# A change to a kernel

A Trainium2 kernel in raw Bass. Each change is traced through the code before it is run; then its result is given, and at the end why.

## The inputs

From the reference program:

~~~python
D_MODEL = 1024
BATCH = 1
SEQ = 256
DEPTH = 2
DEC_BATCH = 1
DEC_SEQ = 64
PAST_LEN = 256
CHUNK = 64
Q_BLOCK = 128
EPS = 1e-6
NEG_INF = -1e30
H_A = 4
DK_A = 32
DV_A = 64
GLA_RANK = 16
GLA_TAU = 16.0
H_D = 4
DK_D = 64
DV_D = 128
H_R = 4
DK_R = 64
DV_R = 64
ROPE_BASE = 10000.0
D_FF = 2816
W_GLA = H_A * DV_A
W_DIFF = H_D * DV_D
W_RET = H_R * DV_R
D_MIX = W_GLA + W_DIFF + W_RET
IN_SPLITS = (GLA_RANK, H_A * DK_A, H_A * DK_A, W_GLA, W_GLA,
             2 * H_D * DK_D, 2 * H_D * DK_D, W_DIFF,
             H_R * DK_R, H_R * DK_R, W_RET, W_RET)
D_IN = 3344
kernel_name = 'hymba_gla_diff_retention_macaron_step'
_drawn_inputs = setup_inputs
def setup_inputs(seed: int = 0) -> dict:
    key = jax.random.key(seed)
    ks = jax.random.split(key, 24)
    f32 = jnp.float32
    def nrm(k, shape, scale):
        return jax.random.normal(k, shape, f32) * scale
    def gain(k, shape):
        return 1.0 + 0.05 * jax.random.normal(k, shape, f32)
    return {
        'x_prompt': nrm(ks[0], (BATCH, SEQ, D_MODEL), 1.0),
        'x_sample': nrm(ks[1], (DEC_BATCH, DEC_SEQ, D_MODEL), 1.0),
        'cache_diff_k': nrm(ks[2], (DEPTH, DEC_BATCH, PAST_LEN, H_D, 2 * DK_D), 1.0),
        'cache_diff_v': nrm(ks[3], (DEPTH, DEC_BATCH, PAST_LEN, H_D, DV_D), 1.0),
        'state_gla': nrm(ks[4], (DEPTH, DEC_BATCH, H_A, DK_A, DV_A), 1.0),
        'state_ret': nrm(ks[5], (DEPTH, DEC_BATCH, H_R, DK_R, DV_R), 1.0),
        'ffn1_norm_pre': gain(ks[6], (DEPTH, D_MODEL)),
        'ffn1_w_up': nrm(ks[7], (DEPTH, D_MODEL, 2 * D_FF), D_MODEL ** -0.5),
        'ffn1_w_down': nrm(ks[8], (DEPTH, D_FF, D_MODEL), D_FF ** -0.5),
        'ffn1_norm_post': gain(ks[9], (DEPTH, D_MODEL)),
        'mix_norm_pre': gain(ks[10], (DEPTH, D_MODEL)),
        'w_in': nrm(ks[11], (DEPTH, D_MODEL, D_IN), D_MODEL ** -0.5),
        'w_gla_a2': nrm(ks[12], (DEPTH, GLA_RANK, H_A * DK_A), GLA_RANK ** -0.5),
        'b_gla_a': nrm(ks[13], (DEPTH, H_A * DK_A), 0.1),
        'gla_norm': gain(ks[14], (DEPTH, H_A, DV_A)),
        'diff_lambda': nrm(ks[15], (DEPTH, 4, DK_D), 0.1),
        'diff_subln': gain(ks[16], (DEPTH, DV_D)),
        'ret_norm': gain(ks[17], (DEPTH, H_R, DV_R)),
        'w_out': nrm(ks[18], (DEPTH, D_MIX, D_MODEL), D_MIX ** -0.5),
        'mix_norm_post': gain(ks[19], (DEPTH, D_MODEL)),
        'ffn2_norm_pre': gain(ks[20], (DEPTH, D_MODEL)),
        'ffn2_w_up': nrm(ks[21], (DEPTH, D_MODEL, 2 * D_FF), D_MODEL ** -0.5),
        'ffn2_w_down': nrm(ks[22], (DEPTH, D_FF, D_MODEL), D_FF ** -0.5),
        'ffn2_norm_post': gain(ks[23], (DEPTH, D_MODEL)),
    }
def setup_inputs(seed=0):
    import zlib
    import numpy as np
    out = dict(_drawn_inputs(seed))
    spreads = {}
    factors = {'diff_lambda': 3.473}
    for name, (base, spread) in spreads.items():
        noise = np.random.default_rng([zlib.crc32(name.encode()), seed]).standard_normal(out[name].shape)
        drawn = base * np.exp(spread * noise) if base else spread * noise
        out[name] = jnp.asarray(drawn.astype(out[name].dtype))
    for name, factor in factors.items():
        out[name] = (out[name] * factor).astype(out[name].dtype)
    return out
~~~

## The kernel

This version passes the check below. Parts that the changes do not touch are left out, as marked.

~~~python
from contextlib import ExitStack
import numpy as np
import concourse.bass as bass
from concourse import mybir
F32 = mybir.dt.float32
F32R = mybir.dt.float32r
U8 = mybir.dt.uint8
ACT = mybir.ActivationFunctionType
ALU = mybir.AluOpType
AX = mybir.AxisListType
P = 128
DEPTH, D, D_FF, D_IN = 2, 1024, 2816, 3344
T_P, T_S, PAST = 256, 64, 256
T = T_P + T_S
KD = D // P
KF = D_FF // P
TOK = (0, 128, 192)
EPS = 1e-6
RANK, H, DK_A, DV_A, DK_D, DV_D, DK_R, DV_R = 16, 4, 32, 64, 64, 128, 64, 64
# ... lines 20 to 25 left out
N_UP, N_DOWN, N_MIX, N_OUT = 2 * KF, 3 * KD, 27, KD
U_F1, U_MIX = 0, N_UP + N_DOWN
U_OUT = U_MIX + N_MIX
# ... lines 29 to 45 left out
LEVELS = (128, 64, 32, 16, 8, 4, 2, 1, 0)
SPLITS = DKK + DV + (GV, GV + 1, RV, RV + 1)
ATT = [(h, b) for h in range(H) for b in range(3)]
KEYS = (1, 2, 3)
BIAS_AT = (0, 128, 384)
OPENING = 4
PIECES = 8
G_BANK = tuple(v if v < OPENING + 2 else (v - OPENING - 2) % 3 for v in range(N_MIX))
G_PRIOR = tuple(max([w for w in range(v) if G_BANK[w] == G_BANK[v]], default=None) for v in range(N_MIX))
def tile_steps(v, *cuts):
    at = (0,) + cuts + (KD,)
# ... lines 57 to 67 stand in the diff
       ("part", 14, 5, 8)]
    + [("tok", 0), ("att_s", 0)] + P8[15][:1] + [("tok", 4)] + P8[15][1:]
    + [("att_s", 1), ("att_a", 0), ("ret_s", 1)] + P8[16]
    + [("ret_state",), ("att_t", 0), ("att_s", 2), ("att_a", 1)] + P8[17][:1] + [("att_o", 0), ("ret_o", 0)] + P8[17][1:]
    + [("att_t", 1), ("att_s", 3), ("att_a", 2), ("ret_o", 1)] + P8[18][:1] + [("att_o", 1), ("ret_mu", 0)] + P8[18][1:]
    + [("att_t", 2), ("att_s", 4), ("att_a", 3), ("ret_mu", 1)] + P8[19][:1] + [("att_o", 2), ("tok", 1)] + P8[19][1:]
    + [("att_t", 3), ("tok", 5), ("att_s", 5), ("att_a", 4)] + P8[20][:1] + [("att_o", 3)] + P8[20][1:]
# ... lines 75 to 84 stand in the diff
       ("out", 4), ("out", 5), ("out", 6), ("out", 7)]
)
def milestones():
    pe, act, dve, pool = [], [], [], []
    for kind, *arg in SCHEDULE:
        n = arg[0] if arg else None
        if kind == "past":
            pe.append(f"kct{n}")
            act.append(f"kct{n}")
        elif kind in ("tok", "ret_kt"):
# ... lines 95 to 119 left out
        elif kind in ("gla_state", "ret_state"):
            pe.append(kind)
            dve.append(kind)
        elif kind in ("gla_o", "rot", "ret_s", "ret_o"):
# ... lines 124 to 145 left out
        elif kind == "stat":
            pe.append(f"ms_{n}")
        elif kind == "root":
            act.append(f"sqrt_{n}")
            dve.append(f"inv_{n}")
        elif kind == "gates":
            act.append("gates")
        elif kind == "spread":
            pe.append(f"spread{n}")
            dve.append(f"head{n}")
# ... lines 156 to 163 stand in the diff
    def add(name, a):
        at[name] = (sum(x.shape[1] for x in parts), a.shape[1])
        parts.append(a.astype(np.float32))
    r = np.arange(P)
    add("ident", np.eye(P))
    add("ones", np.ones((P, 1)))
    add("eps", np.full((P, 1), EPS))
    lam = 0.8 - 0.6 * np.exp(-0.3 * np.arange(DEPTH))
    add("lam", np.tile(np.concatenate([lam, 1.0 - lam])[None, :], (P, 1)))
    add("mean64", np.kron(np.eye(2), np.ones((64, 64))) / 64.0)
    add("head128", np.ones((P, 1)) / 128.0)
    rot = np.zeros((P, P))
# ... lines 176 to 209 left out
    add("mean", mean.reshape(P, -1))
    add("fold", r[:, None] % T_S == np.arange(T_S)[None, :])
    add("pick", pick.reshape(P, -1))
    masks, half = [], r // 64
    for c in LEVELS[2:]:
# ... lines 215 to 221 stand in the diff
    with ctx:
        def sb(name, shape, dt=F32):
            return ctx.enter_context(nc.sbuf_tensor(name, shape, dt))
# ... lines 225 to 227 left out
        raw = [sb(f"raw{s}", [P, KD * P]) for s in range(SLOTS)]
        w_h = [sb(f"w_h{s}", [P, KD * P], F32R) for s in range(SLOTS)]
        w_l = [nc.alloc_sbuf_tensor_at(f"w_l{s}", [P, KD * P], F32R, offset=raw0 + s * 4 * KD * P) for s in range(SLOTS)]
        x = sb("x", [P, KD, T])
        y = sb("y", [P, KD, T])
        NCONST = sum(n for _, n in table_at.values())
        FIRST = table_at["rot"][0]
        N_PAR = 16 * 10
# ... lines 236 to 242 stand in the diff
        gains = [par[:, l, 0:6 * KD].rearrange("p (a k) -> p a k", a=6) for l in range(DEPTH)]
        smalls = [par[:, l, 6 * KD:PARAMS] for l in range(DEPTH)]
        rs = sb("rs", [P, T])
        var = sb("var", [P, 4])
        inv = sb("inv", [P, 4])
        ssum = sb("ssum", [P, T])
        ssum_x = sb("ssum_x", [P, T])
        sq_2 = sb("sq_2", [P, 2 * T])
# ... lines 251 to 288 left out
        scores = place("scores", [P, H, 4, P])
        probs = place("probs", [P, 2, 4 * P])
        near = probs[:, :, :].rearrange("p s c -> p (s c)")[:, 0:H * 3 * 64].rearrange("p (h c) -> p h c", h=H)
# ... lines 292 to 294 left out
        decay = place("decay", [P, T])
# ... lines 296 to 313 left out
        ps = ctx.enter_context(nc.psum_tensor("ps", [P, 8, 512], F32))
        ps_g, ps_m = ps[:, 0:4, :], ps[:, 4:8, :]
        ps_stat, ps_rs = ps[:, 6, :], ps[:, 7, :]
        x_out = const[:, table_at["cos"][0]:table_at["cos"][0] + 3 * D].rearrange("p (i c) -> p i c", i=3)
        def half(i, hf):
            return i, slice(hf * 512, hf * 512 + 512)
        def slot(l, u):
            return (l * UNITS + u) % SLOTS
# ... lines 322 to 328 left out
        masks_loaded = sem("masks_loaded")
# ... lines 330 to 333 left out
        x_new = sem("x_new")
        y_norm = sem("y_norm")
        xn_hi, xn_lo = sem("xn_hi"), sem("xn_lo")
# ... lines 337 to 356 left out
        mem_set = sem("scores_zeroed")
# ... lines 358 to 365 left out
        def after(e, l, who, name):
            e.wait_ge(mix[who], l * len(MILESTONES[who]) + place_of[who][name])
# ... lines 368 to 372 left out
        def _(sp):
# ... lines 374 to 392 left out
            sp.dma_start(x_in[:, 0:2, :], ins["x_prompt"][0].rearrange("(i p) c -> p i c", p=P)).then_inc(x_loaded, 16)
            sp.dma_start(x_in[0:64, 2, :], ins["x_prompt"][0, TOK[2]:T_P, :]).then_inc(x_loaded, 16)
            sp.dma_start(x_in[64:128, 2, :], ins["x_sample"][0]).then_inc(x_loaded, 16)
# ... lines 396 to 418 left out
        def hi(act, l, u, i=0):
            if u >= UNITS:
                l, u = l + 1, u - UNITS
            if l < DEPTH:
                s, cols = slot(l, u), blocks_of(u) * P
                act.wait_ge(raw_in[s], 16 * i + landed(l, u))
                act.activation(w_h[s][:, 0:cols], raw[s][:, 0:cols], ACT.Copy).then_inc(w_hi, 1)
        def lo(dve, l, u, i=0):
            if u >= UNITS:
                l, u = l + 1, u - UNITS
            if l < DEPTH:
                s, cols = slot(l, u), blocks_of(u) * P
                dve.wait_ge(w_hi, 6 * i + (l * UNITS + u + 1))
                dve.tensor_tensor(w_l[s][:, 0:cols], raw[s][:, 0:cols], w_h[s][:, 0:cols], ALU.subtract).then_inc(w_lo, 1)
# ... lines 433 to 439 stand in the diff
                for k in range(5, KD):
                    pool.wait_ge(sq_x, (l * 3 + n) * KD + k + 1)
                    if k > 5:
                        pool.wait_ge(x_add, (l * 3 + n) * 2 + k - 5)
                    i = pool.tensor_tensor(ssum_x[:, :], y[:, 4, :] if k == 5 else ssum_x[:, :], y[:, k, :], ALU.add)
                    i.then_inc(x_add if k < KD - 1 else x_sum_hi, 1)
            def dist(l, n):
                c = LEVELS[n]
# ... lines 448 to 455 left out
            def qk(l, n):
# ... lines 457 to 461 left out
                mark("pool", pool.tensor_tensor(qk_w[n % 2][:, :, cols], z[:, GQ:GQ + 2, cols], w.broadcast_to([P, 2, w.shape[2]]),
                                                ALU.mult), f"qk{n}")
            for v in range(2):
                lo(pool, 0, v)
            for l in range(DEPTH):
                sum_x(l, 0)
                if l == 0:
                    for i in range(PIECES):
                        pool.wait_ge(w_used, SLOTS + 8 + 5 * i)
                        a, b = FIRST + i * (NCONST - FIRST) // PIECES, FIRST + (i + 1) * (NCONST - FIRST) // PIECES
# ... lines 472 to 478 stand in the diff
                               ).then_inc(past_in, 16)
                pool.dma_start(vc[:, :, :], ins["cache_diff_v"][bass.ds(l, 1), 0].rearrange("a (i p) h d -> p (a i) (h d)", p=P)
                               ).then_inc(past_in, 16)
                pool.dma_start(s0_a[:, :], ins["state_gla"][bass.ds(l, 1), 0].rearrange("a h d v -> (a h d) v")
                               ).then_inc(past_in, 16)
                pool.dma_start(s0_r[:, :, :], ins["state_ret"][bass.ds(l, 1), 0].rearrange("a (j h) d v -> (a h d) j v", j=2)
# ... lines 485 to 490 stand in the diff
                        dist(l, 0)
                        dist(l, 1)
# ... lines 493 to 500 stand in the diff
                            dist(l, n + 2)
                    elif kind == "gla_state":
# ... lines 503 to 507 left out
                    elif kind == "tok" and n == 7:
                        after(pool, l, "act", "tok7")
# ... lines 510 to 527 left out
            for hf in range(2):
                r, c = half(2, hf)
                pool.wait_ge(y_scaled, hf + 1)
                pool.tensor_tensor(x_out[:, r, c], x_out[:, r, c], x_in[:, r, c], ALU.add).then_inc(y_last, 1)
# ... lines 532 to 534 left out
        def _(pe):
# ... lines 536 to 541 left out
            def tile_part(s, bank, k0, k1, order=range(KD), xh=xn_h, xl=xn_l):
                for i in range(k0, k1):
                    k = order[i]
                    mm = product(ps[:, bank, 0:T], s, k, xh[:, k, :], xl[:, k, :], i == 0, i == KD - 1)
                if k1 == KD:
                    mm.then_inc(w_used, 1)
            def opening_step(l, u0, n, i, order=range(KD), xh=xn_h, xl=xn_l):
                pe.wait_ge(xn_lo, (l * 4 + n) * KD + i + 1)
                for t in range(OPENING):
                    if i == 0:
# ... lines 552 to 561 stand in the diff
            def stat_y(l, m):
                pe.wait_ge(y_acc, (l * 3 + m + 1) * (KD - 1) + 2)
                for i in range(3):
                    pe.matmul(ps_stat[:, i:i + 1], ssum[:, TOK[i]:TOK[i] + P], C("ones")[:, 0:1], start=i == 0, stop=False,
                              skip_group_check=True)
                pe.wait_ge(y_sq, (l * 3 + m + 1) * KD)
                for i in range(3):
                    mm = pe.matmul(ps_stat[:, i:i + 1], sq[1][:, TOK[i]:TOK[i] + P], C("ones")[:, 0:1], start=False, stop=True,
                                   skip_group_check=True)
                mm.then_inc(ss_mm, 1)
            def spread(l, m):
# ... lines 573 to 580 left out
            def ffn(l, u0, g0, norm, n, m):
                def up_pair(i, q, free):
                    pe.wait_ge(w_lo, 6 * i + (l * UNITS + u0 + 2 * q + 2))
# ... lines 584 to 628 left out
            for k in range(KD):
                if k >= 3:
                    pe.wait_ge(x_new, k - 2)
# ... lines 632 to 639 left out
            def heads_out(bank, j, sc, v_tok, s0, q0):
# ... lines 641 to 644 left out
                for h in pair:
                    pe.matmul(out(h)[:, 0:256], v(h, 0), s(h)[:, 256:512], start=True, stop=False, skip_group_check=True)
# ... lines 647 to 653 stand in the diff
            def shared_free(l, kind, n=""):
                i = SHARED.index((kind, n))
                if i:
                    who, name = READER[SHARED[i - 1][0]]
                    after(pe, l, who, f"{name}{SHARED[i - 1][1]}")
                else:
                    pe.wait_ge(evac, l * GROUPS + G_MIX + OPENING)
            def mixer_step(l, kind, n):
                bank3 = ps[:, 3, :]
                if kind == "past":
                    pe.wait_ge(past_in, (l + 1) * 64)
                    pe.wait_ge(evac, l * GROUPS + G_MIX + OPENING + n + 1)
# ... lines 666 to 710 left out
                elif kind == "gla_state":
# ... lines 712 to 715 left out
                    mark("pe", pe.matmul(ps[:, 4, 256:512], gk_tok[64:128, 2, :], gv_tok[64:128, 2, :], start=True, stop=True,
                                         skip_group_check=True), "gla_state")
# ... lines 718 to 729 left out
                elif kind == "ret_s":
# ... lines 731 to 734 left out
                    for at, w, si, ti, st in ((256, 256, 0, 0, True), (0, 128, P, P, False), (128, 128, TOK[2], TOK[2], False)):
                        for hh, bank in ((0, 3), (1, 7)):
                            r = half_rows(hh)
                            mm = pe.matmul(ps[:, bank, at:at + w], k[r, si:si + P], q[r, ti:ti + w], start=st, stop=at == 128,
                                           skip_group_check=True)
# ... lines 740 to 746 left out
                elif kind == "ret_state":
# ... lines 748 to 750 left out
                    for j in range(2):
                        c = slice(j * P, (j + 1) * P)
                        for i in range(2):
                            pe.matmul(bank3[:, 2 * j * P:(2 * j + 1) * P], rk_tok[:, i, c], rv_tok[:, i, c], start=i == 0, stop=i == 1,
                                      skip_group_check=True)
# ... lines 756 to 767 left out
                elif kind == "att_s":
# ... lines 769 to 776 left out
                    else:
                        for at, w in ((0, PAST), (PAST, P)):
                            for m in range(2):
                                r = half_rows(m)
                                kk = z[r, DKK[h], TOK[2]:T] if at else kc_t[r, h, :]
                                mm = pe.matmul(ps[r, 4, at:at + w], z[r, DQ[h], T_P:T], kk, start=True, stop=True,
                                               skip_group_check=True)
# ... lines 784 to 794 left out
                elif kind == "att_o":
                    h, b = ATT[n]
                    after(pe, l, "act", f"att_t{n}")
                    if b == 0:
                        after(pe, l, "act", f"tok{4 + h}")
                        after(pe, l, *(("act", f"att_o{n - 1}") if h else ("dve", "ret_s1")))
                    for kt in range(KEYS[b]):
                        v = vc[:, kt, h * P:(h + 1) * P] if b == 2 and kt < 2 else dv_tok[:, kt, h, :]
                        o, w = (slice(b * P, (b + 1) * P), P) if b < 2 else (slice(T_P, T), T_S)
                        mm = pe.matmul(ps[:, 7, o], v, probs_t[:, kt, 0:w], start=b == 0, stop=kt == b, skip_group_check=True)
# ... lines 805 to 813 stand in the diff
                            mm = pe.matmul(bank3[0:44, 0:T], C("mean")[:, 44 * q:44 * q + 44], z[:, q, :], start=q == rows[0],
                                           stop=q == rows[-1])
                    else:
                        for i in range(3):
                            mm = pe.matmul(ps[:, STAT_BANK[n], T + i:T + i + 1], z[:, STAT_OF[n], TOK[i]:TOK[i] + P], C("head128"), start=True, stop=True,
                                           skip_group_check=True)
                    mark("pe", mm, f"ms_{n}")
                elif kind == "spread":
# ... lines 822 to 827 left out
                    else:
                        for i in range(3):
                            mm = pe.matmul(ps[:, bank, TOK[i]:TOK[i] + P], inv_h[:, n - 4, i:i + 1].broadcast_to([P, P]), C("ident"),
                                           start=True, stop=True)
                    mark("pe", mm, f"spread{n}")
# ... lines 833 to 839 stand in the diff
                opening(l, U_MIX, 1, 1)
                pe.wait_ge(tables_loaded, PIECES * 16)
                pe.wait_ge(pick_loaded, 16)
                for kind, *arg in SCHEDULE:
                    if kind == "part":
                        v, k0, k1 = arg
                        if k0 == 0:
                            pe.wait_ge(w_lo, l * UNITS + U_MIX + v + 1)
# ... lines 848 to 852 left out
                for v in range(OPENING, N_OUT):
                    pe.wait_ge(w_lo, l * UNITS + U_OUT + v + 1)
# ... lines 855 to 862 left out
        def _(act):
            act.dma_start(const[:, 0:FIRST], ins["tables"][:, 0:FIRST]).then_inc(x_loaded, 16)
            norms = ("ffn1_norm_pre", "ffn1_norm_post", "mix_norm_pre", "mix_norm_post", "ffn2_norm_pre", "ffn2_norm_post")
            for n, name in enumerate(norms):
                r = n * DEPTH * KD
                act.dma_start(par_in[r:r + DEPTH * KD, :], ins[name].rearrange("l (k p) -> (l k) p", p=P)).then_inc(par_loaded, 16)
            act.dma_start(par_in[ROW_B:ROW_B + DEPTH, :], ins["b_gla_a"]).then_inc(par_loaded, 16)
            act.dma_start(par_in[ROW_GLA:ROW_GLA + 2 * DEPTH, :], ins["gla_norm"].rearrange("l (j h) v -> (l j) (h v)", j=2)
                          ).then_inc(par_loaded, 16)
            act.dma_start(par_in[ROW_ATT:ROW_ATT + DEPTH, :], ins["diff_subln"]).then_inc(par_loaded, 16)
            act.dma_start(par_in[ROW_RET:ROW_RET + 2 * DEPTH, :], ins["ret_norm"].rearrange("l (j h) v -> (l j) (h v)", j=2)
                          ).then_inc(par_loaded, 16)
            act.dma_start(a2[:, :, :], ins["w_gla_a2"].rearrange("l r c -> r l c")).then_inc(lam_loaded, 16)
# ... lines 876 to 884 left out
            def root_x(l, m):
                act.wait_ge(x_stat, l * 3 + m + 1)
                act.activation(sq[0][:, :], ps_stat[:, 0:T], ACT.Sqrt, scale=1.0 / D).then_inc(x_root, 1)
            def root_y(l, m, half):
                act.wait_ge(ss_mm, l * 3 + m + 1)
                act.activation(var[:, 0:3], ps_stat[:, 0:3], ACT.Sqrt, scale=(4.0 if half else 1.0) / D).then_inc(ss_sqrt, 1)
            def pre(l, n, norm, m, u0):
                def square(k):
                    act.activation(y[:, k, :], x[:, k, :], ACT.Square).then_inc(sq_x, 1)
                for k in range(KD):
                    act.wait_ge(x_new, (l * 3 + m) * KD + k + 1)
# ... lines 896 to 962 left out
            def mixer_step(l, kind, n):
# ... lines 964 to 969 left out
                elif kind == "tok":
                    dst = dk_tok[:, :, n, :] if n < 4 else dv_tok[:, :, n - 4, :] if n < 8 else \
                        (gv_tok if n < 10 else rv_tok)[:, :, n % 2 * P:(n % 2 + 1) * P]
                    after(act, l, "pe", f"tok{n}")
                    mark("act", act.activation(dst, rows3, ACT.Copy), f"tok{n}")
                elif kind == "logit":
                    after(act, l, "pe", "logit")
                    mark("act", act.activation(wgt[0][:, :], ps[:, 7, 0:T], ACT.Abs, bias=smalls[l][:, C_BIAS:C_BIAS + 1]), "abs")
                    act.drain()
# ... lines 979 to 984 stand in the diff
                    after(act, l, "pool", f"dist{n}")
                    act.activation(w[:, :, 0:c], w[:, :, 0:c], ACT.Exp, scale=-1.0 / 16)
                    mark("act", act.activation(w[:, :, c:2 * c], w[:, :, c:2 * c], ACT.Exp, scale=1.0 / 16), f"weight{n}")
                elif kind == "level":
                    if n == 8:
                        after(act, l, "dve", "score8")
                        from_near = near.rearrange("p h (b c) -> p h b c", c=64)
                        for b in (0, 2):
                            act.activation(scores[0:64, :, b, 0:64], from_near[0:64, :, b, :], ACT.Copy)
                        mark("act", act.activation(scores[64:P, :, 0:3, 64:P], from_near[64:P, :, :, :], ACT.Copy), "placed")
                elif kind == "gla_keys":
# ... lines 996 to 999 left out
                    act.drain()
# ... lines 1001 to 1030 left out
                elif kind == "squares":
                    act.drain()
# ... lines 1033 to 1040 left out
                elif kind == "root":
                    dst, src = (root_a, bank3[0:44, 0:T]) if n == "a" else (var_h[:, STAT_OF[n] - 4, :], ps[:, STAT_BANK[n], T:T + 3])
                    after(act, l, "pe", f"ms_{n}")
                    mark("act", act.activation(dst, src, ACT.Sqrt, bias=C("eps")[0:44 if n == "a" else P, :]), f"sqrt_{n}")
                elif kind == "gates":
                    act.wait_ge(evac, l * GROUPS + G_MIX + N_MIX)
                    mark("act", act.activation(z[:, GR:GR + 4, :], z[:, GR:GR + 4, :], ACT.Silu), "gates")
                elif kind == "spread":
# ... lines 1049 to 1055 stand in the diff
            for l in range(DEPTH):
                ffn(l, U_F1, 0, 0)
                if l == 0:
# ... lines 1059 to 1074 stand in the diff
                        hi(act, l, U_F2 + 3)
                root_y(l, 1, False)
                act.wait_ge(kv_stored, (l + 1) * 64)
# ... lines 1078 to 1080 left out
            for hf in range(2):
                r, c = half(2, hf)
# ... lines 1083 to 1090 left out
        def _(dve):
            dve.sem_inc(y_acc, 2)
            for k in range(KD):
# ... lines 1094 to 1103 left out
                dve.tensor_copy(x[:, k, :], ps[:, X_IN_BANK[k % 3], 0:T]).then_inc(x_new, 1)
            dve.drain()
            def lambda_sums():
# ... lines 1107 to 1112 left out
                dve.drain()
                dve.tensor_reduce(lam_e[:, :], lam_p[:, :, :], axis=AX.X, op=ALU.add).then_inc(lam_s, 1)
            def lambda_final():
# ... lines 1116 to 1119 left out
                dve.drain()
                for l in range(DEPTH):
                    dve.tensor_tensor(smalls[l][:, C_LAM:C_LAM + 1], smalls[l][:, C_LAM:C_LAM + 1], C("lam")[:, l:l + 1], ALU.add)
                dve.drain()
# ... lines 1124 to 1126 left out
                dve.drain()
            def tile(t, k):
                return t[:, k, :] if isinstance(k, int) else t[:, bass.ds(k, 1), :].rearrange("p a t -> p (a t)")
            def split_lo(l, n, k, src, gain, at):
# ... lines 1131 to 1136 left out
                i.then_inc(xn_lo, 1)
# ... lines 1138 to 1141 left out
            def add_first(k):
                dve.tensor_tensor(y[:, k, :], y[:, k, :], ps_rs[:, 0:T], ALU.mult).then_inc(y_norm, 1)
            def post(l, n, norm, update):
                if update:
                    add_first(0)
# ... lines 1147 to 1153 stand in the diff
                    if l == 0 and n == 0 and k == 0:
# ... lines 1155 to 1161 stand in the diff
                dve.scalar_tensor_tensor(ssum[:, :], y[:, 0, :], D * EPS / P, y[:, 1, :], ALU.add, ALU.add)
                dve.drain()
                dve.tensor_tensor(ssum[:, :], ssum[:, :], y[:, 2, :], ALU.add)
                dve.drain()
                dve.tensor_tensor(ssum[:, :], ssum[:, :], y[:, 3, :], ALU.add)
                dve.drain()
                dve.wait_ge(x_sum_hi, l * 3 + m + 1)
                dve.tensor_tensor(ssum[:, :], ssum[:, :], ssum_x[:, :], ALU.add).then_inc(x_sum, 1)
            def root_x(l, m):
                dve.wait_ge(x_root, l * 3 + m + 1)
                dve.reciprocal(rs[:, :], sq[0][:, :])
                dve.drain()
# ... lines 1174 to 1183 left out
            def add_square(l, m, phase, b):
                dve.drain()
                dve.wait_ge(y_sq, l * 3 * KD + (m + (phase * KD + 1)))
                dve.tensor_tensor(ssum[:, :], ssum[:, :], sq[b][:, :], ALU.add).then_inc(y_acc, 1)
            def ffn(l, u0, g0, norm):
                f, phase = norm // 4, norm // 2
                def up_step(i, q, ahead, late):
                    v = 3 * i + q
                    dve.wait_ge(w_used, 6 * i + (SLOTS + l * UNITS + u0 + 2 * q + 2))
# ... lines 1193 to 1196 left out
                    dve.drain()
# ... lines 1198 to 1209 left out
                for v in range(KF - 4, KF):
# ... lines 1211 to 1215 left out
                    dve.drain()
# ... lines 1217 to 1240 left out
            def rows_out(l, m):
                dve.wait_ge(ss_sqrt, l * 3 + m + 1)
                dve.reciprocal(inv[:, 0:3], var[:, 0:3]).then_inc(inv_out, 1)
                dve.drain()
                dve.wait_ge(x_turned, 6)
                for hf in range(2):
                    dve.wait_ge(y_turn, hf + 1)
                    for i in range(2):
                        r, c = half(i, hf)
                        dve.scalar_tensor_tensor(x_out[:, r, c], ps[:, Y_BANK[2 * i + hf], :], inv[:, i:i + 1], x_out[:, r, c],
                                                 ALU.mult, ALU.add).then_inc(y_rows, 1)
            def mixer_step(l, kind, n):
# ... lines 1253 to 1257 left out
                elif kind == "decay":
                    dve.drain()
                    after(dve, l, "act", "softplus")
                    dve.tensor_tensor(qk_w[0][:, 1, :], qk_w[0][:, 0, :], wgt[0][:, :], ALU.subtract)
                    dve.drain()
# ... lines 1263 to 1267 left out
                elif kind == "level":
                    if n == 0:
                        dve.wait_ge(mem_set, l + 1)
                        then_pass(dve)
                        after(dve, l, "pe", "level0")
                        i = dve.tensor_copy(scores[:, :, 3, :], ps_m[:, :, 3 * P:4 * P])
                    elif n == 1:
                        dve.drain()
                        after(dve, l, "pe", "level1")
                        then_pass(dve)
                        for at in (0, 2):
                            i = dve.tensor_copy(scores[0:64, :, at, 64:P], ps_m[0:64, :, 64 * at:64 * at + 64])
                    else:
# ... lines 1281 to 1287 stand in the diff
                    mark("dve", dve.tensor_tensor(q_s[:, :], q_s[:, :], z[:, GQ, T_P:T], ALU.mult), "q_start")
                    after(dve, l, "act", "to_end")
                    after(dve, l, "pe", "level6")
                    mark("dve", dve.tensor_tensor(qk_w[0][:, 1, :], z[:, GK, :], wgt[0][:, :], ALU.mult), "k_end")
                elif kind == "gla_state":
                    after(dve, l, "pe", "gla_state")
                    dve.wait_ge(past_in, (l + 1) * 64)
                    for h in range(H):
# ... lines 1296 to 1303 left out
                elif kind == "att_s":
# ... lines 1305 to 1315 left out
                    dve.drain()
                    mark("dve", dve.tensor_reduce(tiny[:, 8 + 2 * s:8 + 2 * s + maps], pr, axis=AX.X, op=ALU.max, negate=True),
                         f"att_max{n}")
                elif kind == "att_a":
# ... lines 1320 to 1326 left out
                    dve.drain()
                    if b < 2:
                        p1 = probs[:, s, keys:2 * keys]
                        dve.tensor_scalar(p1, p1, inv_p[:, 1:2], smalls[l][:, C_LAM:C_LAM + 1], ALU.mult, ALU.mult)
                        dve.drain()
# ... lines 1332 to 1335 left out
                elif kind == "rot":
                    zt, t = z[:, RQ + n, :], y[:, 7, :]
                    after(dve, l, "pe", f"rot{n}")
                    dve.drain()
                    dve.tensor_tensor(t, ps[:, ROT_BANK[n], 0:T], C("sin"), ALU.mult)
                    dve.tensor_tensor(zt, zt, C("cos"), ALU.mult)
                    dve.drain()
                    mark("dve", dve.tensor_tensor(zt, zt, t, ALU.add), f"rot{n}")
                elif kind == "ret_dec":
                    dve.drain()
# ... lines 1346 to 1370 left out
                elif kind == "ret_mu":
                    dve.drain()
                    after(dve, l, "pe", f"ret_mu{n}")
                    mark("dve", dve.tensor_tensor(y[:, 6 + n, :], y[:, 6 + n, :], bank3[:, 0:T], ALU.subtract), f"ret_xc{n}")
                elif kind == "root":
                    after(dve, l, "act", f"sqrt_{n}")
                    if n == "a":
                        dve.reciprocal(inv_a, root_a)
                        dve.drain()
                        dve.tensor_copy(inv_2[0:44, :], inv_a)
                        dve.drain()
# ... lines 1382 to 1385 left out
                elif kind == "spread":
# ... lines 1387 to 1392 left out
                    if n in (0, 1, 6, 7):
                        dve.drain()
# ... lines 1395 to 1402 left out
            for l in range(DEPTH):
# ... lines 1404 to 1406 left out
                if l == 0:
                    dve.wait_ge(masks_loaded, 16)
                    then_pass(dve)
                    dve.wait_ge(tables_loaded, PIECES * 16)
                def z_tile(v):
                    src = ps[:, G_BANK[v], 0:T]
                    scale = DK_A ** -0.5 if v - 1 == GQ else 0.125 if v - 1 in DQ + (RK, RK + 1) else None
                    dve.wait_ge(w_used, SLOTS + l * UNITS + U_MIX + v + 1)
# ... lines 1415 to 1420 left out
                for v in range(OPENING):
                    z_tile(v)
                for v in (6, 7):
                    lo(dve, l, U_MIX + v)
                for kind, *arg in SCHEDULE:
                    if kind == "part":
                        v, k0, k1 = arg
                        if k1 == KD:
                            z_tile(v)
                            lo(dve, l, U_MIX + v + 4)
                    else:
                        mixer_step(l, kind, arg[0] if arg else None)
                dve.memset(ssum[:, :], D * EPS / P)
                for v in range(N_OUT):
                    if v < KD - 1:
                        add_square(l, v, 1, v % 2)
                    if v < 5:
                        lo(dve, l, U_OUT + 6 + v)
                    if v == N_OUT - 2:
                        lo(dve, l, U_F2 + 3)
# ... lines 1441 to 1457 left out
def kernel(**inputs):
# ... lines 1459 to 1463 left out
    tables, table_at, masks = constants()
    arrays, ins, outs = {}, {}, {}
    for name in _INS + ["tables", "masks"]:
        a = _np.ascontiguousarray(tables if name == "tables" else masks if name == "masks" else inputs[name])
        arrays[f"in_{name}_dram"] = a
        ins[name] = nc.dram_tensor(f"in_{name}_dram", a.shape, _mybir.dt.from_np(a.dtype), kind="ExternalInput").ap()
    for name, shape in _OUTS.items():
        outs[name] = nc.dram_tensor(f"out_{name}_dram", shape, F32, kind="ExternalOutput").ap()
# ... lines 1472 to 1474 left out
~~~

## The check

Each version is built for the chip and then run in the instruction-level simulator with its race detector on. The run must end, and the outputs must be finite and agree with the reference within bounds. A version can fail by a data race, a semaphore race, a deadlock, NaN or inf, wrong values, a read of memory that it has not written, or a refusal by the build. The simulator fills memory that was never written with NaN and refuses most reads of bytes that still belong to an earlier tile.

## Change 1, to the kernel above

~~~diff
--- before.py
+++ after.py
@@ -57,11 +57,11 @@
     return [("part", v, a, b) for a, b in zip(at, at[1:])]
 P8 = {v: tile_steps(v, 4) for v in range(OPENING, N_MIX)}
 SCHEDULE = (
-    tile_steps(4) + [("logit",)] + tile_steps(5) + [("decay",)] + tile_steps(6) + [("past", 0), ("past", 1), ("tok", 8), ("rot", 0), ("weight", 0)]
-    + P8[7][:1] + [("tok", 9), ("rot", 1), ("weight", 1)] + P8[7][1:]
-    + [("part", 8, 0, 5), ("weight", 2), ("level", 0), ("part", 8, 5, 8), ("part", 9, 0, 2), ("weight", 3), ("level", 1),
-       ("part", 9, 2, 7), ("rot", 2), ("weight", 4), ("level", 2), ("part", 9, 7, 8), ("part", 10, 0, 4), ("rot", 3), ("weight", 5),
-       ("level", 3), ("part", 10, 4, 8), ("part", 11, 0, 1), ("tok", 10), ("weight", 6), ("level", 4), ("part", 11, 1, 6),
+    P8[4][:1] + [("logit",)] + P8[4][1:] + P8[5][:1] + [("decay",)] + P8[5][1:] + tile_steps(6) + [("past", 0), ("past", 1), ("rot", 0), ("weight", 0)]
+    + P8[7][:1] + [("rot", 1), ("weight", 1)] + P8[7][1:]
+    + [("part", 8, 0, 5), ("weight", 2), ("level", 0), ("tok", 8), ("part", 8, 5, 8), ("part", 9, 0, 2), ("weight", 3), ("level", 1),
+       ("tok", 9), ("part", 9, 2, 7), ("weight", 4), ("level", 2), ("rot", 2), ("part", 9, 7, 8), ("part", 10, 0, 4), ("weight", 5),
+       ("level", 3), ("rot", 3), ("part", 10, 4, 8), ("part", 11, 0, 1), ("weight", 6), ("level", 4), ("part", 11, 1, 6), ("tok", 10),
        ("weight", 7), ("level", 5), ("part", 11, 6, 8), ("part", 12, 0, 3), ("gla_keys",), ("tok", 11), ("level", 6),
        ("part", 12, 3, 8), ("level", 7), ("ketok",), ("part", 13, 0, 5), ("level", 8), ("ret_dec",), ("part", 13, 5, 8),
        ("gla_state",), ("ret_kt", 0), ("part", 14, 0, 2), ("gla_o", 0), ("gla_o", 1), ("ret_kt", 1), ("part", 14, 2, 5), ("ret_s", 0),
@@ -75,10 +75,10 @@
     + [("att_t", 4), ("att_s", 6), ("att_a", 5)] + P8[21][:1] + [("att_o", 4), ("tok", 2)] + P8[21][1:]
     + [("att_t", 5), ("att_s", 7), ("att_a", 6)] + P8[22][:1] + [("att_o", 5), ("tok", 6)] + P8[22][1:]
     + [("att_t", 6), ("att_s", 8), ("att_a", 7)] + P8[23][:1] + [("att_o", 6), ("tok", 3), ("squares", "a")] + P8[23][1:]
-    + [("att_t", 7), ("att_s", 9), ("att_a", 8)] + P8[24][:1] + [("att_o", 7), ("tok", 7)] + P8[24][1:]
-    + [("stat", "a"), ("att_t", 8), ("att_s", 10), ("att_a", 9), ("root", "a")] + P8[25][:1] + [("att_o", 8)] + P8[25][1:]
+    + [("att_t", 7), ("att_s", 9), ("att_a", 8), ("stat", "a"), ("root", "a")] + P8[24][:1] + [("att_o", 7), ("tok", 7)] + P8[24][1:]
+    + [("att_t", 8), ("att_s", 10), ("att_a", 9)] + P8[25][:1] + [("att_o", 8), ("squares", "b")] + P8[25][1:]
     + [("att_t", 9), ("att_s", 11), ("att_a", 10)] + P8[26][:1]
-    + [("att_o", 9), ("squares", "b"), ("att_a", 11), ("spread", 2), ("spread", 3), ("lo", 2), ("lo", 3)] + P8[26][1:]
+    + [("att_o", 9), ("spread", 2), ("spread", 3), ("att_a", 11), ("lo", 2), ("lo", 3)] + P8[26][1:]
     + [("att_t", 10), ("stat", "b"), ("att_o", 10), ("att_t", 11), ("root", "b"), ("out", 0), ("att_o", 11), ("squares", "c"),
        ("spread", 4), ("stat", "c"), ("root", "c"), ("lo", 4), ("gates",), ("out", 1), ("spread", 5), ("spread", 0), ("lo", 5),
        ("out", 2), ("lo", 0), ("spread", 1), ("spread", 6), ("lo", 1), ("out", 3), ("spread", 7), ("lo", 6), ("lo", 7), ("ahead",),
@@ -156,8 +156,9 @@
     return {"pe": pe, "act": act, "dve": dve, "pool": pool}
 MILESTONES = milestones()
 READER = {"tok": ("act", "tok"), "rot": ("dve", "rot"), "ret_kt": ("act", "ret_kt"), "ketok": ("act", "ketok"), "ret_s": ("dve", "ret_s"),
-          "ret_state": ("dve", "ret_state"), "ret_o": ("dve", "ret_o"), "ret_mu": ("dve", "ret_xc")}
-SHARED = [(kind, "" if not arg else arg[0]) for kind, *arg in SCHEDULE if kind in READER and (kind, *arg) not in (("rot", 0), ("rot", 1))]
+          "ret_state": ("dve", "ret_state"), "ret_o": ("dve", "ret_o"), "ret_mu": ("dve", "ret_xc"), "stat": ("act", "sqrt_")}
+SHARED = [(kind, "" if not arg else arg[0]) for kind, *arg in SCHEDULE
+          if kind in READER and (kind, *arg) not in (("rot", 0), ("rot", 1), ("stat", "b"), ("stat", "c"))]
 ROT_BANK = (6, 7, 3, 3)
 def constants():
     parts, at = [], {}
@@ -215,7 +216,8 @@
         t = 64 * half[:, None] + np.arange(64)[None, :]
         s = r[:, None]
         m = (s // (2 * c) == t // (2 * c)) & (s % (2 * c) < c) & (t % (2 * c) >= c) if c else s == t
-        masks.append(np.concatenate([m, m & (half[:, None] == 1), m], axis=1))
+        m = np.concatenate([m, m & (half[:, None] == 1), m], axis=1)
+        masks.append(m.reshape(P, -1, 2, c)[:, :, 1, :].reshape(P, -1) if c else m)
     return np.concatenate(parts, axis=1), at, np.concatenate(masks, axis=1).astype(np.uint8)
 def build(nc, ins, outs, table_at):
     ctx = ExitStack()
@@ -236,7 +238,7 @@
         NCONST -= 8 * P
         const = sb("const", [P, NCONST])
         pick = sb("pick", [P, 8, P], F32R)
-        mask = sb("mask", [P, 7, 3 * 64], U8)
+        mask = sb("mask", [P, (6 + 2) * 96], U8)
         par = sb("par", [P, DEPTH, PARAMS])
         a2 = sb("a2", [RANK, DEPTH, P])
         lam_e = sb("lam_e", [P, DEPTH * 2])
@@ -433,7 +435,7 @@
         @block.gpsimd
         def _(pool):
             def add_y(l, m):
-                for k in range(1, KD):
+                for k in range(2, KD):
                     pool.wait_ge(y_norm, (l * 3 + m) * KD + k + 1)
                     pool.tensor_tensor(x[:, k, :], x[:, k, :], y[:, k, :], ALU.add).then_inc(x_new, 1)
             def sum_x(l, n):
@@ -472,7 +474,7 @@
                         pool.dma_start(const[:, a:b], ins["tables"][:, a:b]).then_inc(tables_loaded, 16)
                     pool.dma_start(pick[0:44, :, :].rearrange("p a b -> p (a b)"), ins["tables"][0:44, NCONST:]).then_inc(pick_loaded, 16)
                     pool.wait_ge(w_used, SLOTS + 8 + 5 * PIECES)
-                    pool.dma_start(mask[:, :, :].rearrange("p a b -> p (a b)"), ins["masks"]).then_inc(masks_loaded, 16)
+                    pool.dma_start(mask[:, :], ins["masks"]).then_inc(masks_loaded, 16)
                 pool.wait_ge(w_used, SLOTS + l * UNITS + U_MIX)
                 then_pass(pool)
                 pool.dma_start(kc_raw, ins["cache_diff_k"][bass.ds(l, 1), 0].rearrange("a (i p) h d -> p (a i) (h d)", p=P)
@@ -485,6 +487,7 @@
                                ).then_inc(past_in, 16)
                 add_y(l, 0)
                 sum_x(l, 1)
+                pool.memset(near[:, :, :], 0.0)
                 for kind, *arg in SCHEDULE:
                     n = arg[0] if arg else None
                     if kind == "decay":
@@ -493,8 +496,9 @@
                     elif kind == "past" and n == 1:
                         after(pool, l, "pe", "kct1")
                         then_pass(pool)
-                        pool.memset(near[:, :, :], 0.0)
-                        pool.memset(scores[:, :, :, :], 0.0).then_inc(mem_set, 1)
+                        for b in (0, 2):
+                            i = pool.memset(scores[:, :, b, 0:64], 0.0)
+                        i.then_inc(mem_set, 1)
                     elif kind == "weight":
                         qk(l, n)
                         if n < 6:
@@ -552,10 +556,15 @@
                         pe.wait_ge(w_lo, l * UNITS + u0 + t + 1)
                     tile_part(slot(l, u0 + t), t, i, i + 1, order, xh, xl)
             def opening(l, u0, n, m):
-                for i in range(KD):
+                for i in range(KD // 2):
                     opening_step(l, u0, n, i)
-                    if i == KD - 2:
+                for t in range(OPENING):
+                    if t == OPENING - 1:
                         stat_x(l, m)
+                    for i in range(KD // 2, KD):
+                        if t == 0:
+                            pe.wait_ge(xn_lo, (l * 4 + n) * KD + i + 1)
+                        tile_part(slot(l, u0 + t), t, i, i + 1)
             def stat_x(l, m):
                 pe.wait_ge(x_sum, l * 3 + m + 1)
                 pe.matmul(ps_stat[:, 0:T], C("ones").broadcast_to([P, P]), ssum[:, :], start=True, stop=True).then_inc(x_stat, 1)
@@ -647,7 +656,7 @@
                 for h in pair:
                     pe.matmul(out(h)[:, 128:256], v(h, 1), s(h)[:, 0:128], start=False, stop=False, skip_group_check=True)
                 for h in pair:
-                    pe.matmul(out(h)[:, 256:320], v(h, 2), s(h)[:, 192:256], start=False, stop=False, skip_group_check=True)
+                    pe.matmul(out(h)[:, 256:320], v(h, 2)[64:P, :], s(h)[64:P, 192:256], start=False, stop=False, skip_group_check=True)
                 for h in pair:
                     mm = pe.matmul(out(h)[:, 256:320], s0(h), q0(h), start=False, stop=True, skip_group_check=True)
                 return mm
@@ -805,9 +814,12 @@
                     mark("pe", mm, f"att_o{n}")
                 elif kind == "stat":
                     after(pe, l, "act", f"squares_{n}")
-                    after(pe, l, "act", {"a": "tok7", "b": "sqrt_a", "c": "att_t11"}[n])
-                    if n == "b":
+                    if n == "a":
+                        shared_free(l, kind, n)
+                    elif n == "b":
                         after(pe, l, "dve", "head2")
+                    else:
+                        after(pe, l, "act", "att_t11")
                     if n == "a":
                         rows = list(ROW_AT)
                         for q in rows:
@@ -833,7 +845,7 @@
                 elif kind == "out":
                     if n == 0:
                         pe.wait_ge(evac, l * GROUPS + G_MIX + N_MIX)
-                        after(pe, l, "act", "sqrt_a")
+                        after(pe, l, "act", "tok7")
                     opening_step(l, U_OUT, 2, n, HEAD_ORDER, xw_h, xw_l)
             for l in range(DEPTH):
                 ffn(l, U_F1, G_F1, 0, 0, 0)
@@ -979,6 +991,8 @@
                     act.activation(wgt[0][:, :], wgt[0][:, :], ACT.Exp, scale=-1.0)
                     act.drain()
                     mark("act", act.activation(wgt[0][:, :], wgt[0][:, :], ACT.Ln, bias=1.0), "softplus")
+                    hi(act, l, U_MIX + 8)
+                    act.preload_act_table(ACT.Exp)
                 elif kind == "weight":
                     c = LEVELS[n]
                     w = wgt[n % 2][:, 0:T_P if c >= 64 else T].rearrange("p (b c) -> p b c", c=2 * c)
@@ -1049,7 +1063,8 @@
                     after(act, l, "dve", f"head{n}")
                     split_hi(l, 2, n, y, None)
                 elif kind == "ahead":
-                    hi(act, l, U_OUT + 5)
+                    for v in (4, 5):
+                        hi(act, l, U_OUT + v)
             for v in range(2):
                 hi(act, 0, v)
             act.wait_ge(params, 1)
@@ -1059,16 +1074,19 @@
                     act.wait_ge(lam_s, 1)
                     act.activation(lam_e[:, :], lam_e[:, :], ACT.Exp).then_inc(lam_s, 1)
                 pre(l, 1, 2, 1, U_MIX)
-                for v in range(6, 9):
+                act.preload_act_table(ACT.Exp)
+                for v in (6, 7):
                     hi(act, l, U_MIX + v)
                 for kind, *arg in SCHEDULE:
                     if kind == "part":
-                        if arg[2] == KD:
+                        if arg[2] == KD and arg[0] + 5 < N_MIX + OPENING:
                             hi(act, l, U_MIX + arg[0] + 5)
                     else:
                         mixer_step(l, kind, arg[0] if arg else None)
                 for v in range(N_OUT):
                     y_tile(l, v, None, 1, v % 6, v % 2, 3, SLOTS + l * UNITS + U_OUT + v + 1)
+                    if v == 0:
+                        act.preload_act_table(ACT.Sqrt)
                     if v < 5:
                         hi(act, l, U_OUT + 6 + v)
                     if v == N_OUT - 2:
@@ -1147,7 +1165,6 @@
                     dve.drain()
                     dve.tensor_tensor(x[:, 0, :], x[:, 0, :], y[:, 0, :], ALU.add).then_inc(x_new, 1)
                     add_first(1)
-                    add_first(2)
                 for k in range(KD):
                     if norm is not None:
                         split_lo(l, n, k, x, norm, k)
@@ -1155,7 +1172,12 @@
                         dve.wait_ge(w_lo, 2)
                         lo(dve, l, 2)
                         lo(dve, l, 3)
-                    if update and k + 3 < KD:
+                    if update and k == 0:
+                        dve.drain()
+                        dve.tensor_tensor(x[:, 1, :], x[:, 1, :], y[:, 1, :], ALU.add).then_inc(x_new, 1)
+                        add_first(2)
+                        add_first(3)
+                    elif update and k + 3 < KD:
                         add_first(k + 3)
             def sum_x(l, m):
                 dve.wait_ge(sq_x, (l * 3 + m) * KD + 4)
@@ -1281,7 +1303,14 @@
                         dve.drain()
                         after(dve, l, "pe", f"level{n}")
                         then_pass(dve)
-                        i = dve.copy_predicated(near, mask[:, n - 2:n - 1, :].broadcast_to([P, H, 3 * 64]), ps_m[:, :, 0:3 * 64])
+                        c = LEVELS[n]
+                        if c:
+                            pairs = lambda t: t.rearrange("p h (g a c) -> p h g a c", a=2, c=c)[:, :, :, 1, :]
+                            m = mask[:, (n - 2) * 96:(n - 1) * 96].rearrange("p (o g c) -> p o g c", o=1, c=c)
+                            i = dve.copy_predicated(pairs(near), m.broadcast_to([P, H, 96 // c, c]), pairs(ps_m[:, :, 0:3 * 64]))
+                        else:
+                            m = mask[:, 6 * 96:8 * 96].rearrange("p (o t) -> p o t", o=1)
+                            i = dve.copy_predicated(near, m.broadcast_to([P, H, 3 * 64]), ps_m[:, :, 0:3 * 64])
                     mark("dve", i, f"score{n}")
                 elif kind == "gla_keys":
                     after(dve, l, "act", "from_start")
~~~

### Trace

**Step 1. The diff by hunk.**
- `SCHEDULE` head: `logit` and `decay` go inside tiles 4 and 5; `tok` 8, 9, 10 and `rot` 2, 3 move later.
- `SCHEDULE` tail: `stat a`, `root a` move before `tok 7`; `squares b` moves before `att_s 11`; `spread` 2, 3 before `att_a 11`.
- `READER`/`SHARED`: `stat a` joins the bank 3 chain.
- Masks: only the odd half of each pair is kept; `mask` is `(6 + 2) * 96` wide; one DMA.
- Pool: `add_y` starts at 2; the `near` memset is earlier; the `scores` memset is narrower.
- PE: `opening` order; `heads_out` takes rows 64:128; waits of `stat` and `out` 0.
- ACT: `hi` of units 8 and `U_OUT + 4` move; table preloads.
- DVE: `post` adds tile 1; `copy_predicated` goes over pairs.

**Step 2. Packed masks.** For n = 2..7, c is 32, 16, 8, 4, 2, 1. A row of 192 columns reshapes to (96/c, 2, c) and index 1 keeps 96. For c = 32 that is 3 groups of 32, for c = 1 it is 96 groups of 1. The last entry, c = 0, keeps 192 columns. The total is 6*96 + 192 = 768, the tile's width exactly. Are any true bits dropped? The mask demands `t % (2 * c) >= c`, and each 64-column block is a multiple of 2c, so true bits lie only in the kept half.

**Step 3. The predicated copy.** `pairs(near)` is [128, 4, 96/c, c] with steps 192, 2c, 1; PSUM has steps 512, 2c, 1; the mask broadcasts to the same shape from `(n - 2) * 96`. At n = 7 the mask slice is 480:576, and n = 8 reads 576:768. Each operand has three free dims and one PSUM input. The element counts agree.

**Step 4. Narrower zeroing of `scores`.** Which columns does `heads_out` read? `[:, 256:512]` is blocks 2 and 3, `[:, 0:128]` is block 0, and the new operand is `[64:P, 192:256]`, block 1's upper columns. Block 3 is filled whole at level 0. In blocks 0 and 2, rows 0:64 get columns 64:128 at level 1 and 0:64 from `placed`; rows 64:128 get columns 64:128 from `placed` and 0:64 from the memset of `(0, 2)`. In block 1, `scores[64:P, :, 0:3, 64:P]` covers what is read. Nothing unwritten is met.

**Step 5. Half-row matmul.** `v(h, 2)[64:P, :]` and `s(h)[64:P, 192:256]` both start at partition 64, contraction 64. Token tile 2 begins at 192, so rows 64:128 are tokens 256..319, the sample. Dropping rows 0:64 drops prompt keys, which must not reach the sample. Does a partial row tile endanger the bank? The Trainium skill's tensor-engine tiling text warns that different row tiles must not write one PSUM bank at the same time. Here the matmuls of one pair follow each other on the one queue; whether they overlap is not settled by the printed lines. The skill's PSUM page says that such a collision raises an error, so some risk stays.

**Step 6. Early `near` memset.** `near` lies in `probs`, a `place` buffer. It no longer waits for `after(pool, l, "pe", "kct1")`. Is FFN 1 finished there? `sum_x(l, 1)` on the same queue waits for `sq_x`, which follows `x_new` and therefore the down products. Does `probs` share bytes with `kc_raw`, whose DMA was issued earlier and which PE reads for `kct`? The placements are left out. The `scores` memset, still behind `kct1`, is consistent with `kc_raw` lying there, but that does not prove it. For the readers, `mem_set` fires on a later Pool memset and `dve.wait_ge(mem_set, l + 1)` precedes level 2.

**Step 7. `x_new` and `y_norm`.** DVE now adds tiles 0 and 1, Pool 2..7: still 8 increments. `add_first` runs 0, 1, then 2, 3, then 4 at k = 1, up to 7 at k = 4: 8 in ascending order. Can Pool's tile 2 be counted as tile 1? Pool waits for the third `y_norm`, which comes from `add_first(2)`, issued on strict-FIFO DVE behind the tile 1 add. The drain before that add covers `y[:, 1, :]`. A hang would need ACT to wait for `x_new` 2 before it gives `xn_hi` 0; `pre` waits for k + 1 at trip k, and its remaining body is left out.

**Step 8. `opening`.** Steps 0..3 run across four tiles, then tile 0 takes 4..7 and waits for `xn_lo` up to 8, and tiles 1 and 2 follow. `stat_x` comes before tile 3's end, in bank 6. `w_used` rises in tile order 0, 1, 2, 3 as before. `x_sum` depends on squares and on the additions, not on these tiles, so no cycle closes.

**Step 9. `hi` order.** ACT does 6, 7, then 8 in `logit`, then 9 at tile 4's end. `logit` stands before that end, so `w_hi` stays in unit order. DVE's `lo` of 8 after tile 4 waits for ACT's softplus, whose input is PE's `logit` in mid tile 4: no cycle. At the other end v = 25 gives unit 30 = `U_OUT + 3`; v = 26 gives 31, excluded by `< 31`, and `ahead` does `U_OUT` 4, 5. DVE's `ahead` is left out; PE's later consumer is the loop `for v in range(OPENING, N_OUT)` after the schedule.

**Step 10. Bank 3 chain.** The order becomes tok 8, tok 9, rot 2, rot 3, tok 10, tok 11. `tok 8` has index 0 and waits for the evacuation; `rot 2` waits for `tok9`. Late on, `tok 3`, `stat a`, `tok 7`: `stat a` waits for `tok3`, and `tok 7` waits for `sqrt_` + `a`, which `root` marks. `out` 0 waits for `tok7`, now the last reader. `stat b` loses its `sqrt_a` wait, yet `head2` follows DVE's `root a`, which waits for it.

**Step 11. Moved `squares b` and `spread`.** `squares b` follows `att_o 8`, head 2's last block. Its target in `z` must be dead before `att_s 11`; `STAT_OF[n] - 4` indexes `var_h`, so a target among 4..7 is suggested. Diff tiles are first consumed around parts 14 and 15, which suggests they sit later in `z`. For `spread` 2, 3 the PE bank guard is left out; a guard on `att_a11` would now hang, since DVE's spread precedes it.

**Step 12. Weighing.** No printed line gives a fault. The riskiest new access is the `near` memset without `kct1`; its readers are closed by `dve.wait_ge(mem_set, l + 1)`, its overlap with `kc_raw` only by unseen placement. Next would be a hang at `spread`, then the row-tile overlap. The forecast is a pass.

Verdict before the run: it passes the check (chance of passing: 73 in 100).

### Result

The version failed with a data race.

~~~text
PsumBankConflict: PSUM bank conflict (core 0): PE WRITE(ps) and the earlier PE WRITE(ps) both use PSUM bank 3, partitions 0-31, and nothing orders them: the earlier instruction is PE instruction #2294 and engine PE is only synchronized with PE instructions through #2272. PSUM collision: two Tensor Engine matmuls from different row tiles (stationary operands at SBUF partitions 64 and 0, tiling mode 64x64) write the same PSUM bank quadrant (partitions 0-63 and 0-63) without ordering. The PE array runs different row tiles of one tiling mode concurrently; on trn2 this is NRT error 1004 (PSUM_COLLISION) at 4 or more fp32 columns per matmul and silently wrong sums at 1-2 columns.
Prior Instruction I-2535 :  PE Matmult out=[dt.float32@ps_set+1792:[[4096, 64], [1, 64]]] in=[dt.float32@scores_r_72_set+131264:[[2048, 64], [1, 64]], dt.float32@rv_tok_73_set+49664:[[768, 64], [1, 64]]] start_tensor_calc=False stop_tensor_calc=False tile_size=(64, 64) tile_position=(64, 0) 
Current Instruction I-2537 :  PE Matmult out=[dt.float32@ps_set+1792:[[4096, 64], [1, 64]]] in=[dt.float32@q_r_90_set:[[128, 64], [1, 64]], dt.float32@s0_r_88_set:[[128, 64], [1, 64]]] start_tensor_calc=False stop_tensor_calc=True tile_size=(64, 64) tile_position=(0, 0) 
~~~

## Trying a fix

Step 5 left this open: I-2535 is the third product, `rv_tok` against `scores_r`, row tile (64, 0); I-2537 is `s0(h), q0(h)`, (0, 0), same bank 3 quadrants. Restoring 128 rows in the third product removes the overlap; rows 0:64 of block 1 then need zeros again, in one added memset.

~~~diff
--- before.py
+++ after.py
@@ -497,4 +497,5 @@
                         after(pool, l, "pe", "kct1")
                         then_pass(pool)
+                        pool.memset(scores[0:64, :, 1, 64:P], 0.0)
                         for b in (0, 2):
                             i = pool.memset(scores[:, :, b, 0:64], 0.0)
@@ -657,5 +658,5 @@
                     pe.matmul(out(h)[:, 128:256], v(h, 1), s(h)[:, 0:128], start=False, stop=False, skip_group_check=True)
                 for h in pair:
-                    pe.matmul(out(h)[:, 256:320], v(h, 2)[64:P, :], s(h)[64:P, 192:256], start=False, stop=False, skip_group_check=True)
+                    pe.matmul(out(h)[:, 256:320], v(h, 2), s(h)[:, 192:256], start=False, stop=False, skip_group_check=True)
                 for h in pair:
                     mm = pe.matmul(out(h)[:, 256:320], s0(h), q0(h), start=False, stop=True, skip_group_check=True)
~~~

The third product again takes all 128 rows, as in the passing kernel, so it is no 64-row tile beside `s0(h)`. The added memset covers exactly the rows and columns it reads unwritten and precedes the last memset, which carries `mem_set`; no count moves. The retention scores are filled by lines the change left alone. The remaining risk is a fault behind `ret_o`, above all the moved `spread` 2, 3 and `squares b` with their left-out guards. A pass is likelier. Chance of passing: 80 in 100.

The patched version passed the check.

The run confirms that the full-row product with block 1's zeros passes the check; the patched version was not run on a chip. It cures the fault and gives up the half-row contraction and part of the narrower zeroing. A wait before `s0(h), q0(h)` on the third product's completion would be another place to mend. That the retention scores are filled whole rests on left-out lines. Neither hunk was tested alone.

## Why change 1 failed

The deciding rule is in the message and on the Trainium skill's PSUM page: different row tiles of one tiling mode run concurrently and must not write one bank quadrant unordered. Before the change the third product took all 128 rows, so it did not share the state product's 64-row mode.

A chip would be harmed: 64 columns exceed the four at which the PSUM page gives error 1004.

The trace in hindsight. Step 5 reached the place and the rule, then left it: "whether they overlap is not settled by the printed lines". It never worked out the row tile of the next matmul.

The printed load of `s0_r`, `"a (j h) d v -> (a h d) j v", j=2`, with `DK_R` = 64, puts the two heads of a pair at partitions 0 and 64. One head's state product therefore has row tile 0 and contraction 64, against row tile 64 for the new operand, into the same `out(h)[:, 256:320]`. The Trainium skill's TensorE page says that such row tiles overlap, starting about 4 ns apart.

Step 12's "No printed line gives a fault" is thus false, and it ranked the `near` memset above the row tiles. The patched version keeps that early memset and passes. Step 4 rightly found the narrowed zeroing sufficient, but only while the half-row operand stands.

To carry over. When a matmul in an accumulation group is cut to a partial row range, write down the start partition and the tile size, rows and columns, of its neighbours into the same PSUM bank quadrant: equal tiling mode with different row tiles can collide unless a wait for the earlier one's completion or an explicit drain stands between them, and queue order alone does not prevent it.
